# A change to a kernel

A Trainium2 kernel in raw Bass. Each change is traced through the code before it is run; then its result is given, and at the end why.

## The inputs

From the reference program:

~~~python
D_MODEL = 2048
BATCH = 1
SEQ = 256
DEPTH = 2
A_WIDTH = D_MODEL // 2
B_WIDTH = D_MODEL - A_WIDTH
A_GROUPS = 8
A_GROUP_DIM = A_WIDTH // A_GROUPS
CHUNK = 128
CONV_WIDTH = 3
ATTN_HEAD_DIM = 128
ATTN_HEADS = D_MODEL // ATTN_HEAD_DIM
DILATED_BRANCHES = ((128, 1), (512, 4), (2048, 16))
ATTN_BLOCK = 128
ROPE_THETA = 10000.0
FFN_DIM = 4 * D_MODEL
N_EVEN = (DEPTH + 1) // 2
N_ODD = DEPTH // 2
RMS_EPS = 1e-6
LN_EPS = 1e-5
ROPE_DIM = 64
Q_BLOCK = 128
NORM_EPS = 1e-6
NEG_INF = -1e30
DA_HEADS = 4
DA_QK_DIM = 64
DA_V_DIM = 128
DA_WIDTH = DA_HEADS * DA_V_DIM
DA_SUBLN_EPS = 1e-5
SW_HEADS = 16
SW_KV_HEADS = 2
SW_HEAD_DIM = 64
SW_WINDOW = 128
SW_WIDTH = SW_HEADS * SW_HEAD_DIM
SW_KV_WIDTH = SW_KV_HEADS * SW_HEAD_DIM
MLA_HEADS = 4
MLA_NOPE_DIM = 128
MLA_ROPE_DIM = 64
MLA_V_DIM = 128
MLA_Q_RANK = 512
MLA_KV_RANK = 512
MLA_WIDTH = MLA_HEADS * MLA_V_DIM
D_MIX = DA_WIDTH + SW_WIDTH + MLA_WIDTH
D_IN = 5952
_drawn_inputs = setup_inputs
def setup_inputs(seed=0):
    out = dict(first_inputs(seed))
    for name, value in second_inputs(seed + 1).items():
        if name != "x":
            out[name + "_2"] = value
    return out
def setup_inputs(seed=0):
    import zlib
    import numpy as np
    out = dict(_drawn_inputs(seed))
    spreads = {}
    factors = {'pre_norm_w_2': 3.189,
     'post_norm_w_2': 4.845,
     'diff_lambda_q1_2': 3.382,
     'diff_lambda_k1_2': 3.653,
     'diff_lambda_q2_2': 8.0,
     'diff_lambda_k2_2': 4.761,
     'diff_subln_w_2': 8.0,
     'sink_logits_2': 7.836,
     'mla_q_norm_w_2': 8.0,
     'mla_kv_norm_w_2': 8.0}
    for name, (base, spread) in spreads.items():
        noise = np.random.default_rng([zlib.crc32(name.encode()), seed]).standard_normal(out[name].shape)
        drawn = base * np.exp(spread * noise) if base else spread * noise
        out[name] = jnp.asarray(drawn.astype(out[name].dtype))
    for name, factor in factors.items():
        out[name] = (out[name] * factor).astype(out[name].dtype)
    return out
~~~

## The kernel

This version passes the check below. Parts that the changes do not touch are left out, as marked.

~~~python
import math
import numpy as np
import concourse.bass as bass
from concourse import mybir
from contextlib import ExitStack
F32 = mybir.dt.float32
F32R = mybir.dt.float32r
I32 = mybir.dt.int32
ACT = mybir.ActivationFunctionType
ALU = mybir.AluOpType
AXIS_X = mybir.AxisListType.X
P = 128
TOKENS = 256
TB = TOKENS // P
D = 2048
KB = D // P
UNITS = 16
LAYERS = 2
A_BLOCKS = 8
HEADS = 16
FFN_QUARTERS = 4
DA_HEADS, SW_BLOCKS, MLA_HEADS = 4, 8, 4
N_MIX0 = 5 * A_BLOCKS
N_OUT = KB
N_MLP = FFN_QUARTERS * 2 * KB
N_QKV = 3 * HEADS
# ... lines 27 to 30 left out
N_MLA = 2 * MLA_HEADS
N_LAYER2 = N_DA + N_KV + N_SW + N_LATENT + N_MLA + N_OUT
C_MIX0 = 0
C_OUT0 = C_MIX0 + N_MIX0
C_MLP0 = C_OUT0 + N_OUT
C_QKV = C_MLP0 + N_MLP
C_OUT1 = C_QKV + N_QKV
C_MLP1 = C_OUT1 + N_OUT
# ... lines 39 to 41 left out
LOADED = CHUNKS + AHEAD
NORM_EPS = 1e-6
LN_EPS = 1e-5
SUBLN_EPS = 1e-5
# ... lines 46 to 52 stand in the diff
NORMS = 6
G_PRE = 0
G_POST = G_PRE + NORMS * KB
CONV = G_POST + NORMS * KB
Q_NORM = CONV + 3 * A_BLOCKS
# ... lines 58 to 66 left out
def squares_post(n):
    return 2 * KB * n + KB
def build(nc, stream, x_t, columns, lambdas, w_spatial, b_spatial, positions, tables, out):
    ctx = ExitStack()
    with ctx:
        def sb(name, shape, dt=F32):
            return ctx.enter_context(nc.sbuf_tensor(name, shape, dt))
        sems = {}
        def sem(name):
            if name not in sems:
                sems[name] = ctx.enter_context(nc.semaphore(name))
            return sems[name]
        with nc.sbuf_tensor("raw", [P, 4, UNITS * P], F32) as raw:
            pass
        w_low = sb("w_low", [P, 4, UNITS * P], F32R)
        w_high = sb("w_high", [P, 4, UNITS * P], F32R)
        xs = sb("xs", [P, KB, 2, TOKENS], F32R)
        inner = sb("inner", [P, KB, 2, TOKENS], F32R)
        h = sb("h", [P, KB, TOKENS])
        with nc.sbuf_tensor("branch", [P, KB, TOKENS], F32) as branch:
            pass
        with nc.sbuf_tensor("latent", [P, 2 * LATENT, 2, TOKENS], F32R) as latent:
# ... lines 89 to 95 left out
        ident = consts[:, 0:P]
        ones = consts[:, P:2 * P]
# ... lines 98 to 102 left out
        rope2 = sb("rope2", [P, 2, TOKENS])
        rope_s = sb("rope_s", [P, 2, TOKENS])
        corr = sb("corr", [P, 2, TOKENS])
# ... lines 106 to 108 left out
        sq = sb("sq", [P, 2, TOKENS])
        sum_sq = sb("sum_sq", [P, TOKENS])
        step = sb("step", [P, 2, TOKENS])
        latent_sq = step
        head_sq = step[:, 0, :]
# ... lines 114 to 119 left out
        v_t = sb("v_t", [P, TOKENS])
        v_nat = sb("v_nat", [P, TB, P])
        kw_t = sb("kw_t", [P, TOKENS])
        vw_nat = sb("vw_nat", [P, TB, P])
        kr_t = sb("kr_t", [P, TOKENS])
        qr_t = kw_t
# ... lines 126 to 138 stand in the diff
        def denom(bank, t=None):
            return small[:, 4 + 2 * bank:6 + 2 * bank] if t is None else small[:, 4 + 2 * bank + t:5 + 2 * bank + t]
        def inverse(bank, t=None):
            return small[:, 8 + 2 * bank:10 + 2 * bank] if t is None else small[:, 8 + 2 * bank + t:9 + 2 * bank + t]
        def exp_sink(bank):
            return small[:, 12 + 2 * bank:14 + 2 * bank]
# ... lines 145 to 151 stand in the diff
        score = [psum_bank(f"score{i}") for i in range(2)]
        head_out = psum_bank("head_out")
        extra = psum_bank("extra")
        landed = [sem(f"landed_{s}") for s in range(4)]
        high_ready, low_ready = sem("high_ready"), sem("low_ready")
        product_done, corr_ready, summed = sem("product_done"), sem("corr_ready"), sem("summed")
        def dyn(t, i):
            return t[:, i] if isinstance(i, int) else t[:, bass.ds(i, 1)].rearrange("p a b -> p (a b)")
# ... lines 160 to 165 left out
        def column(i):
            return dyn_col(col, i)
        def latent_gain(l, i):
            return column((Q_NORM if i < LATENT else KV_NORM - LATENT) + i + LATENT * l)
        def at(value):
            return max(value, 0) if isinstance(value, int) else value
        block = ctx.enter_context(nc.Block())
        @block.sync
        def _(sp):
# ... lines 175 to 178 left out
            for part in range(4):
                b = part * KB // 4
                sp.dma_start(h[:, b:b + KB // 4, :], x_t[:, b:b + KB // 4, :]).then_inc(sem(f"x_landed_{part}"), 16)
# ... lines 182 to 190 left out
            with sp.Fori(1, LOADED // 4) as i:
                for s in range(4):
                    sp.wait_ge(product_done, 4 * i + (s - 3))
                    load(4 * i + s, s)
            for c in range(LOADED - LOADED % 4, LOADED):
                sp.wait_ge(product_done, c - 3)
                load(c, c % 4)
            for part in range(4):
                b = part * KB // 4
                sp.wait_ge(sem("h_ready"), KB * (NORMS - 1) + b + KB // 4)
# ... lines 201 to 203 left out
        def _(pe):
# ... lines 205 to 211 left out
            def product(c, s, x, units=UNITS, ready=None, hooks=None):
                pe.wait_ge(high_ready, c + 1)
                pe.wait_ge(summed, at(c - 3))
                first_of[0] = 0
                for kt in range(units):
                    if hooks and kt in hooks:
                        hooks[kt]()
                    if ready:
                        ready(kt)
                    high_unit(s, kt, x)
                pe.wait_ge(low_ready, c + 1)
# ... lines 223 to 232 stand in the diff
                    for s in range(3):
                        high_unit(s, kt, xs)
                        mm = low_unit(s, kt, xs, kt == KB - 1)
                        if kt == KB - 1:
                            mm.then_inc(product_done, 1)
            def product_early(c, split0, late, order=None, hooks=None):
                order = order or list(range(KB))
                early = KB - late
                first_of[0] = order[0]
                for s in range(3):
                    pe.wait_ge(high_ready, c + s + 1)
                    pe.wait_ge(summed, c + s - 3)
                    for i, kt in enumerate(order[:early]):
                        if hooks and early * s + i in hooks:
                            hooks[early * s + i]()
                        if s == 0:
                            pe.wait_ge(sem("inner_ready"), split0 + i + 1)
                        high_unit(s, kt, inner)
                for s in range(3):
                    for i, kt in enumerate(order[early:]):
                        if s == 0:
                            pe.wait_ge(sem("inner_ready"), split0 + early + i + 1)
                        high_unit(s, kt, inner)
                    pe.wait_ge(low_ready, c + s + 1)
# ... lines 257 to 281 stand in the diff
                pe.wait_ge(sem("prob_t_ready"), at(u - 1))
                for (lo, hi, t0) in ((0, P, 0), (P, COLS, P)):
                    for i, (q, k) in enumerate(pairs):
                        mm = nc.tensor.matmul(score[bank][:, lo:hi], q[:, t0:t0 + P], k[:, 0:hi - lo],
                                              start=(i == 0), stop=(i == len(pairs) - 1))
                mm.then_inc(sem("scores_done"), 1)
            def turn_prob(u, bank, count=1):
                pe.wait_ge(sem("prob_ready"), u + count)
                for lo, to in ((0, 0), (P, P), (2 * P, 2 * P)):
                    mm = nc.tensor.transpose(score[bank][:, to:to + P], prob[:, bank, lo:lo + P], ident)
                mm.then_inc(sem("prob_turned"), count)
            def turn_value(v, o):
                pe.wait_ge(sem("v_scaled"), v + 1)
                pe.wait_ge(sem("out_read"), at(o))
                for n in range(TB):
                    mm = nc.tensor.transpose(head_out[:, TOKENS + n * P:TOKENS + (n + 1) * P],
                                             v_t[:, n * P:(n + 1) * P], ident)
                mm.then_inc(sem("v_turned"), 1)
            def weigh(u, bank, values, o, v=None, part=(0, P), count=1, last=True):
                pe.wait_ge(sem("prob_t_ready"), u + count)
                if v is not None:
                    pe.wait_ge(sem("v_ready"), v + 1)
                pe.wait_ge(sem("out_read"), at(o))
                a, b = part
                nc.tensor.matmul(head_out[a:b, 0:TOKENS], values[:, 0, a:b], prob_t[:, bank, 0:TOKENS],
                                 start=True, stop=False, skip_group_check=True)
# ... lines 308 to 321 stand in the diff
                        product(c + 3, 3, xs, hooks={STAT_AT: lambda: stat_pre(n, n), SPREAD_AT: lambda: spread(r)})
                    with pe.Fori(int(first), KB // 4) as i:
                        for s in range(4):
                            product(c + 4 * i + s, s, xs)
# ... lines 326 to 337 stand in the diff
            product(2, 2, xs, hooks={12: lambda: stat_pre(0, 0)})
            def turn_av(j):
                pe.wait_ge(sem("av_gelu"), j + 1)
                pe.wait_ge(sem("av_copied"), at(j))
                for n in range(TB):
                    mm = nc.tensor.transpose(head_out[:, n * P:(n + 1) * P], (q_t, k_t)[j % 2][:, n * P:(n + 1) * P],
                                             ident)
                mm.then_inc(sem("av_turned"), 1)
# ... lines 346 to 351 left out
            def mix(j):
                pe.wait_ge(sem("av_staged"), j + 1)
                pe.wait_ge(sem("mix_read"), at(j))
                for n in range(TB):
                    mm = nc.tensor.matmul(head_out[:, n * P:(n + 1) * P], v_nat[:, n, :], dyn(spatial, j),
                                          start=True, stop=True, skip_group_check=True)
                mm.then_inc(sem("mix_done"), 1)
            def gating(j, first):
                c = A_BLOCKS + 4 * j
                product(c, 0, xs)
                if first:
                    turn_av(A_BLOCKS - 1)
                    pe.wait_ge(sem("spatial_ready"), 1)
                product(c + 1, 1, xs)
                product(c + 2, 2, xs)
                product(c + 3, 3, xs, hooks={12: lambda: mix(j)})
# ... lines 368 to 376 stand in the diff
                    pe.wait_ge(sem("rotated"), 2 * hd + 2)
                scores(hd, bank, [(q_t, k_t)], ready)
            def dilated(i, first):
# ... lines 380 to 402 left out
            dilated(0, True)
            with pe.Fori(1, HEADS // 4) as i:
                dilated(i, False)
# ... lines 406 to 415 stand in the diff
                stat_post(3 + l, r0 - 1)
                def diff_scores(hd):
                    def ready():
                        pe.wait_ge(sem("rotated"), rot0 + 2 * hd + 2)
                    for j in range(2):
                        a = j * (P // 2)
                        scores(u0 + 2 * hd + j, j, [(q_t[a:a + P // 2, :], k_t[a:a + P // 2, :])], ready)
# ... lines 423 to 429 stand in the diff
                def diff_weigh(hd):
                    weigh(u0 + 2 * hd, 0, v_nat, o0 + hd, v=v0 + hd, count=2)
                def differential(hd):
                    c = c0 + 4 * hd
                    product(c, 0, xs)
# ... lines 435 to 487 left out
                def latent_stat(i):
                    pe.wait_ge(sem("latent_squared"), 2 * LATENT * l + i + 1)
                    pe.wait_ge(sem("scale_ready"), 9 + 7 * l + i // LATENT)
                    for n in range(TB):
                        mm = nc.tensor.matmul(extra[:, TOKENS + n:TOKENS + n + 1], latent_sq[:, i % 2, n * P:(n + 1) * P],
                                              ones[:, 0:1], start=(i % LATENT == 0 and n == 0),
                                              stop=(i % LATENT == LATENT - 1), skip_group_check=True)
                    mm.then_inc(sem("latent_counted"), 1)
                c = c0 + N_DA + N_KV + N_SW
                for i in range(N_LATENT):
                    hooks = {1: {14: lambda: window_turns(SW_BLOCKS - 1)}, LATENT + 2: {4: lambda: spread(r0 + 5)}}
# ... lines 499 to 505 left out
                def latent_products(c, s, hd):
# ... lines 507 to 509 left out
                    pe.wait_ge(high_ready, c + 1)
                    pe.wait_ge(summed, c - 1 + int(hd == 0))
                    pe.wait_ge(sem("latent_ready"), 2 * LATENT * (l + 1))
                    for m in range(4):
                        for kt in range(LATENT):
                            w = w_high[:, s, (LATENT * m + kt) * P:(LATENT * m + kt + 1) * P]
                            for part in range(2):
                                nc.tensor.matmul(where[m], w, latent[:, base[m] + kt, part, :],
                                                 start=(m % 2 == 0 and kt == 0 and part == 0), stop=False,
                                                 skip_group_check=True)
                    pe.wait_ge(low_ready, c + 1)
                    for m in range(4):
                        for kt in range(LATENT):
                            w = w_low[:, s, (LATENT * m + kt) * P:(LATENT * m + kt + 1) * P]
                            mm = nc.tensor.matmul(where[m], w, latent[:, base[m] + kt, 0, :], start=False,
                                                  stop=(kt == LATENT - 1), skip_group_check=True)
                    mm.then_inc(product_done, 1)
# ... lines 527 to 538 left out
                for hd in range(MLA_HEADS):
                    hooks = {6: lambda: mla_scores(hd - 1)} if hd else {
                        4: lambda: latent_stat(N_LATENT - 2), 12: lambda: latent_stat(N_LATENT - 1)}
                    if hd > 1:
                        hooks[2] = lambda: mla_weigh(hd - 2)
                    product(c + 2 * hd, (2 * hd) % 4, xs, hooks=hooks)
                    if hd == 0:
                        spread(r0 + 6)
                    latent_products(c + 2 * hd + 1, (2 * hd + 1) % 4, hd)
# ... lines 548 to 554 stand in the diff
        @block.scalar
        def _(act):
            def high(c, s, units=UNITS):
                act.wait_ge(landed[s], (c - s) * 4 + 16)
                nc.scalar.activation(w_high[:, s, 0:units * P], raw[:, s, 0:units * P], ACT.Copy)\
                    .then_inc(high_ready, 1)
            def ahead(c, s, units=UNITS):
                high(c + AHEAD, (s + AHEAD) % 4, units)
            def corr_out(c, s):
# ... lines 564 to 569 stand in the diff
                nc.scalar.activation(sq[:, s % 2, :], src, ACT.Square).then_inc(sem("squared"), 1)
            def input_high(n, b):
                nc.scalar.activation(xs[:, b, 0, :], h[:, b, :], ACT.Copy,
                                     scale=column(G_PRE + KB * n + b)).then_inc(sem("xs_high"), 1)
            def norm_input(n, c):
                for b in range(KB):
                    act.wait_ge(sem("h_ready"), KB * (n - 1) + b + 1)
                    input_high(n, b)
                    square(h[:, b, :], squares_pre(n) + b, b, lambda: None)
                    if b == KB // 2:
                        high(c + 3, 3)
            def gain(m, b):
                act.wait_ge(sem("squared"), squares_post(m) + b + 1)
# ... lines 583 to 605 stand in the diff
                            j = 4 * i + s
                            c = c0 + 2 * KB * q + j
                            corr_out(c, s)
                            if not (first_four and s == 0):
                                ahead(c, s)
                            split_high(src0 + KB * q + j, j, s % 2)
                    if first:
# ... lines 613 to 632 stand in the diff
            def swap(rot, c, s, half):
                act.wait_ge(summed, c + 1)
                act.wait_ge(sem("rot_sin"), at(rot))
# ... lines 636 to 672 left out
            for j in range(A_BLOCKS):
# ... lines 674 to 676 left out
                act.wait_ge(sem("av_turned"), at(j - 1))
# ... lines 678 to 681 left out
            def gating(j, first):
                c = A_BLOCKS + 4 * j
                for s in range(4):
# ... lines 685 to 687 left out
                    if s == 3:
                        act.wait_ge(sem("au_scaled"), j + 1)
                        act.wait_ge(sem("source_ready"), at(2 * j))
# ... lines 691 to 693 left out
                    if s == 2:
                        split_high(2 * j, A_BLOCKS + j, 0)
                    if s == 3:
                        split_high(2 * j + 1, j, 1)
            gating(0, True)
            with act.Fori(1, A_BLOCKS) as j:
# ... lines 700 to 711 stand in the diff
                nc.scalar.activation(dyn2(inner, hd, 0), head_out[:, 0:TOKENS], ACT.Copy)\
                    .then_inc(sem("inner_high"), 1)
            def dilated(i, first):
# ... lines 715 to 742 left out
            with act.Fori(0, LAYERS) as l:
                c0, u0, o0, v0 = C_LAYER2 + N_LAYER2 * l, 16 + 28 * l, 16 + 16 * l, 16 + 9 * l
                rot0, gate0, src0, done0 = 32 + 22 * l, 16 * l, 144 + 16 * l, 16 + 24 * l
# ... lines 746 to 819 left out
                for i in range(N_LATENT):
# ... lines 821 to 825 left out
                    nc.scalar.activation(latent[:, i, 0, :], scaled[:, i % 2, :], ACT.Copy,
                                         scale=latent_gain(l, i)).then_inc(sem("latent_high"), 1)
# ... lines 828 to 857 left out
        def _(pool):
            def add_squares(k0, stats=None, count=KB):
                pool.wait_ge(sem("squared"), k0 + 2)
                pool.wait_ge(sem("square_added"), k0)
                if stats is not None:
                    pool.wait_ge(sem("stat_done"), stats)
                nc.gpsimd.tensor_tensor(sum_sq[:, :], sq[:, 0, :], sq[:, 1, :], ALU.add)\
                    .then_inc(sem("square_added"), 2)
                for b in range(2, count):
                    pool.wait_ge(sem("squared"), k0 + b + 1)
                    pool.wait_ge(sem("square_added"), k0 + b)
                    nc.gpsimd.tensor_tensor(sum_sq[:, :], sum_sq[:, :], sq[:, b % 2, :], ALU.add)\
# ... lines 870 to 875 stand in the diff
            pool.wait_ge(sem("half_set"), 1)
            add_squares(squares_pre(0))
            root(0)
            pool.wait_ge(sem("spatial_landed"), 16)
            nc.gpsimd.affine_select(out=spatial, in_=spatial, compare_op=ALU.is_ge, fill=0.0, base=0,
                                    pattern=[[0, A_BLOCKS], [1, P]], channel_multiplier=-1)\
# ... lines 882 to 898 left out
        def _(dve):
            V = nc.vector
            def low(c, s, units=UNITS):
                dve.wait_ge(high_ready, c + 1)
                V.tensor_tensor(w_low[:, s, 0:units * P], raw[:, s, 0:units * P], w_high[:, s, 0:units * P],
                                ALU.subtract).then_inc(low_ready, 1)
            def ahead(c, s, units=UNITS):
                low(c + AHEAD, (s + AHEAD) % 4, units)
            def sum_halves(c, s, to=None):
                dve.wait_ge(corr_ready, c + 1)
                V.tensor_tensor(y[:, s % 2, :] if to is None else to, acc[s][:, 0:TOKENS], corr[:, s % 2, :], ALU.add)\
                    .then_inc(summed, 1)
            def scale_by(to, c, s, scale, done):
                dve.wait_ge(summed, c + 1)
# ... lines 913 to 924 stand in the diff
                dve.wait_ge(sem("scale_ready"), copied + 1)
            def xs_low(n, b):
                dve.wait_ge(sem("xs_high"), KB * n + b + 1)
                V.scalar_tensor_tensor(out=xs[:, b, 1, :], in0=h[:, b, :], scalar=column(G_PRE + KB * n + b),
                                       in1=xs[:, b, 0, :], op0=ALU.mult, op1=ALU.subtract)\
# ... lines 930 to 953 stand in the diff
                    low(c + 3, 3)
            def norm_scale(r, sd, copied):
                mean(r, D, NORM_EPS, "stat_done", sd + 1)
                scale_out(r, copied, scale_pre[:, :])
            def split_low(split, b, s):
                dve.wait_ge(sem("inner_high"), split + 1)
# ... lines 960 to 974 stand in the diff
                        for s in range(4):
                            j = 4 * i + s
                            c = c0 + 2 * KB * q + j
                            up = up0 + KB * q + j
                            sum_halves(c, s)
                            scale_by(scaled[:, s % 2, :], c, s, scale_pre[:, :], "up_scaled")
                            dve.wait_ge(sem("up_scaled"), up + 1)
                            V.scalar_tensor_tensor(out=source[:, s % 2, :], in0=scaled[:, s % 2, :], scalar=0.0,
                                                   in1=scaled[:, s % 2, :], op0=ALU.max, op1=ALU.mult)\
                                .then_inc(sem("source_ready"), 1)
                            if not (first_four and s == 0):
                                ahead(c, s)
                            split_low(split0 + KB * q + j, j, s % 2)
                    if first:
# ... lines 989 to 1011 stand in the diff
                quarter(FFN_QUARTERS - 1, False, True)
            def rotate_cos(c, s, table):
                dve.wait_ge(summed, c + 1)
                V.tensor_tensor(scaled[:, 0, :], y[:, s % 2, :], table[:, 0, :], ALU.mult).then_inc(sem("rot_cos"), 1)
            def rotate(rot, cos, table, to, free):
                dve.wait_ge(sem("swapped_ready"), rot + 1)
                V.tensor_tensor(turned[:, :], swapped[:, :], table[:, 1, :], ALU.mult).then_inc(sem("rot_sin"), 1)
# ... lines 1019 to 1021 left out
                V.tensor_tensor(to[:, :], scaled[:, 0, :], turned[:, :], ALU.add).then_inc(sem("rotated"), 1)
            def mask_max(u, bank, mask, scale, neg_sink=None):
                dve.wait_ge(sem("scores_done"), u + 1)
                dve.wait_ge(sem("prob_turned"), at(u - 1))
                V.scalar_tensor_tensor(out=prob[:, bank, :], in0=score[bank][:, 0:COLS], scalar=scale, in1=mask,
                                       op0=ALU.mult, op1=ALU.add).then_inc(sem("masked"), 1)
# ... lines 1028 to 1035 left out
            def normalise(u, bank, sink=None):
                dve.wait_ge(sem("exp_ready"), 2 * u + 2)
                if sink is not None:
                    dve.wait_ge(sem("sink_ready"), sink + 1)
                    V.tensor_tensor(denom(bank), denom(bank), exp_sink(bank), ALU.add).then_inc(sem("sink_added"), 1)
# ... lines 1041 to 1053 left out
            for j in range(A_BLOCKS):
                sum_halves(j, j % 4)
                dve.wait_ge(sem("av_gelu"), at(j - 1))
                scale_by(scaled[:, j % 2, :], j, j, scale_pre[:, :], "av_scaled")
                ahead(j, j % 4)
            def gating(j, first):
# ... lines 1060 to 1063 left out
                if first:
                    dve.wait_ge(sem("av_copied"), A_BLOCKS)
# ... lines 1066 to 1072 left out
                    V.tensor_scalar(av_var, av_moments[:, 1:4:2], LN_EPS, None, ALU.add).then_inc(sem("av_var_ready"), 1)
# ... lines 1074 to 1080 left out
                V.tensor_tensor(conv_in[:, 2:], scaled[:, 1, :], v_t[:, :], ALU.mult).then_inc(sem("conv_in_ready"), 1)
# ... lines 1082 to 1084 left out
                for tap in (1, 2):
                    dve.wait_ge(sem("tap"), 3 * j + tap)
                    V.scalar_tensor_tensor(out=q_t[:, :], in0=conv_in[:, tap:tap + TOKENS],
                                           scalar=column(CONV + A_BLOCKS * tap + j), in1=q_t[:, :],
                                           op0=ALU.mult, op1=ALU.add).then_inc(sem("tap"), 1)
                ahead(c + 1, 1)
                dve.wait_ge(sem("mix_done"), at(j))
# ... lines 1092 to 1100 left out
                V.tensor_tensor(source[:, 0, :], scaled[:, 0, :], q_t[:, :], ALU.mult).then_inc(sem("source_ready"), 1)
# ... lines 1102 to 1112 left out
                V.tensor_tensor(source[:, 1, :], k_t[:, :], turned[:, :], ALU.mult).then_inc(sem("source_ready"), 1)
# ... lines 1114 to 1132 left out
            for i, (turn, shift) in enumerate(((0.25, math.pi / 2), (0.0, 0.0))):
# ... lines 1134 to 1142 left out
                V.tensor_scalar(rope2[:, i, :], rope2[:, i, :], -limit, None, ALU.max).then_inc(sem("angle_ready"), 1)
# ... lines 1144 to 1148 left out
            V.tensor_reduce(lam_dot, tanh_g[:, :].rearrange("p (i f) -> p i f", f=64), AXIS_X, ALU.add)\
                .then_inc(sem("dots_ready"), 1)
            V.tensor_scalar(neg_sinks, col[:, SINK:SINK + 16 * LAYERS], -1.0, None, ALU.mult).then_inc(sem("sinks_ready"), 1)
            V.tensor_tensor(subln_gain, col[:, SUBLN:SUBLN + LAYERS], col[:, LAM_INIT + LAYERS:LAM_INIT + 2 * LAYERS],
                            ALU.mult).then_inc(sem("gains_ready"), 1)
# ... lines 1154 to 1159 left out
            dve.wait_ge(sem("lam_exp_ready"), 1)
            link(V.tensor_tensor(lam, lam_exp[:, 0:2 * LAYERS:2], lam_exp[:, 1:2 * LAYERS:2], ALU.subtract))
            link(V.tensor_tensor(lam, lam, col[:, LAM_INIT:LAM_INIT + LAYERS], ALU.add))
            dve.wait_ge(sem("sine_ready"), 2)
# ... lines 1164 to 1210 left out
            with dve.Fori(0, LAYERS) as l:
                c0, u0, o0, v0, r0 = C_LAYER2 + N_LAYER2 * l, 16 + 28 * l, 16 + 16 * l, 16 + 9 * l, 8 + 8 * l
                rot0, gate0, split0, done0, sd0 = 32 + 22 * l, 16 * l, 160 + 16 * l, 16 + 24 * l, 4 + 5 * l
# ... lines 1214 to 1408 left out
def weight_stream(w_in_ab, w_out_ab, w_qkv, w_o, w_up, w_down, w_in_2, w_uq_2, w_ukv_2, w_out_2):
    stream = np.zeros((LOADED, P, UNITS, P), np.float32)
    at = [0]
# ... lines 1412 to 1414 left out
    def blocks(w, first, count=1, width=P):
# ... lines 1416 to 1418 left out
    width = A_BLOCKS * P
    blocks(w, width, A_BLOCKS)
    for j in range(A_BLOCKS):
        for part in (3, 4, 2, 0):
# ... lines 1423 to 1430 left out
        for part in range(3):
# ... lines 1432 to 1435 left out
    for layer in range(LAYERS):
# ... lines 1437 to 1457 left out
        order = list(range(512))
# ... lines 1459 to 1483 left out
def shape_tables():
# ... lines 1485 to 1490 left out
    parts = [np.eye(P), np.ones((P, P))]
# ... lines 1492 to 1525 left out
~~~

## The check

Each version is built for the chip and then run in the instruction-level simulator with its race detector on. The run must end, and the outputs must be finite and agree with the reference within bounds. A version can fail by a data race, a semaphore race, a deadlock, NaN or inf, wrong values, a read of memory that it has not written, or a refusal by the build. The simulator fills memory that was never written with NaN and refuses most reads of bytes that still belong to an earlier tile.

## Change 1, to the kernel above

~~~diff
--- before.py
+++ after.py
@@ -46,7 +46,7 @@
 MASKED = -1e30
 NORM_GROUPS = [(0, 1), (1, 1)] + [(b, 2) for b in range(2, KB, 2)]
 FIRST_SPLITS = [2, 8]
-STAT_AT, SPREAD_AT = 0, 8
+STAT_AT, SPREAD_AT = 4, 12
 LATE = 4
 LATENT = 4
 COLS = 3 * P
@@ -126,13 +126,12 @@
         gate = sb("gate", [P, TOKENS])
         tanh_g = sb("tanh_g", [P, TOKENS])
         normed = source[:, 1, :]
-        diag = sb("diag", [P, TOKENS])
         prob = sb("prob", [P, 2, COLS])
         prob_t = sb("prob_t", [P, 2, COLS])
         conv_in = prob[:, 0, 0:TOKENS + 2]
         bn = prob[:, 1, 0:TB * 12].rearrange("p (n k f) -> p n k f", n=TB, k=2)
         lam_vectors = prob_t[:, :, 0:256]
-        small = sb("small", [P, 72])
+        small = sb("small", [P, 74])
         minus_half = sb("minus_half", [P, TB])
         def neg_max(bank, t=None):
             return small[:, 2 * bank:2 * bank + 2] if t is None else small[:, 2 * bank + t:2 * bank + t + 1]
@@ -145,7 +144,7 @@
         mean_of, root_of = small[:, 16:18], small[:, 18:20]
         av_moments, av_var, av_root = small[:, 20:24], small[:, 24:26], small[:, 26:28]
         lam_dot, lam_exp, lam = small[:, 28:32], small[:, 32:36], small[:, 36:38]
-        subln_gain, neg_sinks = small[:, 38:40], small[:, 40:72]
+        subln_gain, neg_sinks, unused = small[:, 38:40], small[:, 40:72], small[:, 72:74]
         def psum_bank(name):
             return ctx.enter_context(nc.psum_tensor(name, [P, 512], F32))
         acc = [psum_bank(f"acc{i}") for i in range(4)]
@@ -223,10 +222,25 @@
                 for kt in range(units):
                     mm = low_unit(s, kt, x, kt == units - 1)
                 mm.then_inc(product_done, 1)
+            def product_last(c, s, x, m):
+                whole = acc[s][:, 0:TOKENS]
+                pe.wait_ge(high_ready, c + 1)
+                pe.wait_ge(summed, c - 3)
+                for kt in range(KB):
+                    for part in range(2):
+                        nc.tensor.matmul(whole, w_high[:, s, kt * P:(kt + 1) * P], x[:, kt, part, :],
+                                         start=(kt == 0 and part == 0), stop=False)
+                pe.wait_ge(sem("square_added"), squares_post(m) + KB - 1)
+                column_sums(sum_sq[:, :], True, False)
+                pe.wait_ge(low_ready, c + 1)
+                for kt in range(KB):
+                    mm = nc.tensor.matmul(whole, w_low[:, s, kt * P:(kt + 1) * P], x[:, kt, 0, :],
+                                          start=False, stop=(kt == KB - 1))
+                mm.then_inc(product_done, 1)
             def product_first(c, n):
                 pe.wait_ge(high_ready, c + 3)
                 pe.wait_ge(low_ready, c + 3)
-                pe.wait_ge(summed, at(c))
+                pe.wait_ge(summed, c - 1)
                 first_of[0] = 0
                 for kt in range(KB):
                     pe.wait_ge(sem("xs_ready"), KB * n + kt + 1)
@@ -257,25 +271,26 @@
                     for kt in range(KB):
                         mm = low_unit(s, kt, inner, kt == KB - 1)
                     mm.then_inc(product_done, 1)
-            def sum_over_features(parts, done):
-                for i, part in enumerate(parts):
-                    for n in range(TB):
-                        mm = nc.tensor.matmul(extra[:, TOKENS + n:TOKENS + n + 1], part[:, n * P:(n + 1) * P],
-                                              ones[:, 0:1], start=(i == 0 and n == 0), stop=(i == len(parts) - 1),
-                                              skip_group_check=True)
-                mm.then_inc(sem(done), 1)
+            def column_sums(part, first, last):
+                for n in range(TB):
+                    mm = nc.tensor.matmul(extra[:, TOKENS + n:TOKENS + n + 1], part[:, n * P:(n + 1) * P],
+                                          ones[:, 0:1], start=(first and n == 0), stop=last, skip_group_check=True)
+                return mm
+            def sum_over_features(part, done):
+                column_sums(part, True, True).then_inc(sem(done), 1)
             def spread(r):
-                pe.wait_ge(sem("diag_ready"), r + 1)
-                nc.tensor.matmul(extra[:, 0:TOKENS], ones, diag[:, :], start=True, stop=True)\
-                    .then_inc(sem("spread_done"), 1)
+                pe.wait_ge(sem("root_ready"), r + 1)
+                for n in range(TB):
+                    mm = nc.tensor.matmul(extra[:, n * P:(n + 1) * P], root_of[:, n:n + 1].to_broadcast([P, P]), ident,
+                                          start=True, stop=True, skip_group_check=True)
+                mm.then_inc(sem("spread_done"), 1)
             def stat_pre(n, copied):
                 pe.wait_ge(sem("scale_ready"), at(copied))
                 pe.wait_ge(sem("square_added"), squares_pre(n) + KB)
-                sum_over_features([sum_sq[:, :]], "stat_done")
+                sum_over_features(sum_sq[:, :], "stat_done")
             def stat_post(m, r):
-                pe.wait_ge(sem("square_added"), squares_post(m) + KB - 1)
                 pe.wait_ge(sem("squared"), squares_post(m) + KB)
-                sum_over_features([sum_sq[:, :], sq[:, 1, :]], "square_added")
+                column_sums(sq[:, 1, :], False, True).then_inc(sem("square_added"), 1)
                 spread(r)
             def scores(u, bank, pairs, q_ready):
                 q_ready()
@@ -308,14 +323,19 @@
                 mm = nc.tensor.matmul(head_out[a:b, P:TOKENS], values[:, 1, a:b], prob_t[:, bank, TOKENS:COLS],
                                       start=False, stop=True, skip_group_check=True)
                 mm.then_inc(sem("head_done"), 1)
-            def out_section(c0, split0, late, order=None, hooks=None):
+            def last_products(c, m):
+                for s in range(3):
+                    product(c + s, s, inner)
+                product_last(c + 3, 3, inner, m)
+            def out_section(c0, split0, late, m, order=None, hooks=None):
                 product_early(c0, split0, late, order, hooks)
                 product(c0 + 3, 3, inner)
-                with pe.Fori(1, KB // 4) as i:
+                with pe.Fori(1, KB // 4 - 1) as i:
                     for s in range(4):
                         product(c0 + 4 * i + s, s, inner)
-            def mlp_section(c0, split0, n, r):
-                def quarter(q, first):
+                last_products(c0 + KB - 4, m)
+            def mlp_section(c0, split0, n, r, m):
+                def quarter(q, first, last):
                     c = c0 + 2 * KB * q
                     if first:
                         product_first(c, n)
@@ -326,12 +346,15 @@
                     c = c + KB
                     product_early(c, split0 + KB * q, LATE)
                     product(c + 3, 3, inner)
-                    with pe.Fori(1, KB // 4) as i:
+                    with pe.Fori(1, KB // 4 - int(last)) as i:
                         for s in range(4):
                             product(c + 4 * i + s, s, inner)
-                quarter(0, True)
-                with pe.Fori(1, FFN_QUARTERS) as q:
-                    quarter(q, False)
+                    if last:
+                        last_products(c + KB - 4, m)
+                quarter(0, True, False)
+                with pe.Fori(1, FFN_QUARTERS - 1) as q:
+                    quarter(q, False, False)
+                quarter(FFN_QUARTERS - 1, False, True)
             product(0, 0, xs, ready=lambda kt: pe.wait_ge(sem("xs_ready"), kt + 1))
             product(1, 1, xs)
             pe.wait_ge(sem("tables_landed"), 16)
@@ -368,9 +391,9 @@
             gating(0, True)
             with pe.Fori(1, A_BLOCKS) as j:
                 gating(j, False)
-            out_section(C_OUT0, 0, 2, order=[b for j in range(A_BLOCKS) for b in (A_BLOCKS + j, j)])
+            out_section(C_OUT0, 0, 2, 0, order=[b for j in range(A_BLOCKS) for b in (A_BLOCKS + j, j)])
             stat_post(0, 1)
-            mlp_section(C_MLP0, 16, 1, 2)
+            mlp_section(C_MLP0, 16, 1, 2, 1)
             stat_post(1, 3)
             def dilated_scores(hd, bank):
                 def ready():
@@ -406,10 +429,10 @@
             def last_dilated_turns():
                 turn_value(HEADS - 1, HEADS - 1)
                 turn_prob(HEADS - 1, 1)
-            out_section(C_OUT1, 80, 1, hooks={
+            out_section(C_OUT1, 80, 1, 2, hooks={
                 10: last_dilated_turns, 24: lambda: weigh(HEADS - 1, 1, v_nat, HEADS - 1, v=HEADS - 1)})
             stat_post(2, 5)
-            mlp_section(C_MLP1, 96, 3, 6)
+            mlp_section(C_MLP1, 96, 3, 6, 3)
             with pe.Fori(0, LAYERS) as l:
                 c0, u0, o0, v0, r0 = C_LAYER2 + N_LAYER2 * l, 16 + 28 * l, 16 + 16 * l, 16 + 9 * l, 8 + 8 * l
                 rot0 = 32 + 22 * l
@@ -423,7 +446,7 @@
                 def diff_stat(hd):
                     pe.wait_ge(sem("head_squared"), DA_HEADS * l + hd + 1)
                     pe.wait_ge(sem("scale_ready"), 5 + 7 * l + hd)
-                    sum_over_features([head_sq], "stat_done")
+                    sum_over_features(head_sq, "stat_done")
                 def diff_turns(hd):
                     turn_value(v0 + hd, o0 + hd)
                     turn_prob(u0 + 2 * hd, 0, count=2)
@@ -548,7 +571,7 @@
                     if hd:
                         mla_turns(hd - 1)
                 hd = MLA_HEADS - 1
-                out_section(c + N_MLA, 160 + KB * l, 2, hooks={
+                out_section(c + N_MLA, 160 + KB * l, 2, 4 + l, hooks={
                     2: lambda: mla_weigh(hd - 1), 6: lambda: mla_scores(hd), 34: lambda: mla_turns(hd),
                     41: lambda: mla_weigh(hd)})
             stat_post(NORMS - 1, 23)
@@ -564,6 +587,9 @@
                 act.wait_ge(product_done, c + 1)
                 act.wait_ge(summed, at(c - 1))
                 nc.scalar.activation(corr[:, s % 2, :], acc[s][:, TOKENS:], ACT.Copy).then_inc(corr_ready, 1)
+            def corr_skipped(c):
+                act.wait_ge(summed, c - 1)
+                nc.scalar.activation(corr[:, 1, 0:TB], acc[3][:, 0:TB], ACT.Copy).then_inc(corr_ready, 1)
             def square(src, k, s, ready):
                 ready()
                 act.wait_ge(sem("square_added"), at(k - 1))
@@ -583,23 +609,30 @@
                 nc.scalar.activation(dyn(branch, b), dyn(branch, b), ACT.Copy, scale=column(G_POST + KB * m + b))\
                     .then_inc(sem("gained"), 1)
             def out_section(c0, m):
-                def four(i):
+                def one(i, s):
+                    c = c0 + 4 * i + s
+                    corr_out(c, s)
+                    ahead(c, s)
+                    square(dyn(branch, 4 * i + s), squares_post(m) + 4 * i + s, s,
+                           lambda: act.wait_ge(summed, c + 1))
+                    gain(m, 4 * i + s)
+                def last(b, s):
+                    ahead(c0 + b, s)
+                    square(acc[s][:, 0:TOKENS], squares_post(m) + b, s,
+                           lambda: act.wait_ge(product_done, c0 + b + 1))
+                    nc.scalar.activation(branch[:, b, :], acc[s][:, 0:TOKENS], ACT.Copy,
+                                         scale=column(G_POST + KB * m + b)).then_inc(sem("gained"), 1)
+                    corr_skipped(c0 + b)
+                with act.Fori(0, KB // 4 - 1) as i:
                     for s in range(4):
-                        c = c0 + 4 * i + s
-                        corr_out(c, s)
-                        if s < 3:
-                            ahead(c, s)
-                        square(dyn(branch, 4 * i + s), squares_post(m) + 4 * i + s, s,
-                               lambda: act.wait_ge(summed, c + 1))
-                        if s == 3:
-                            ahead(c, s)
-                        gain(m, 4 * i + s)
-                with act.Fori(0, KB // 4) as i:
-                    four(i)
+                        one(i, s)
+                for s in range(3):
+                    one(KB // 4 - 1, s)
+                last(KB - 1, 3)
             def split_high(src, b, s):
                 act.wait_ge(sem("source_ready"), src + 1)
                 nc.scalar.activation(dyn2(inner, b, 0), source[:, s, :], ACT.Copy).then_inc(sem("inner_high"), 1)
-            def mlp_section(c0, src0, m):
+            def mlp_section(c0, src0, m, after_first=None):
                 def quarter(q, first, last):
                     def up_four(i, first_four):
                         for s in range(4):
@@ -613,20 +646,29 @@
                         up_four(0, True)
                     with act.Fori(int(first), KB // 4) as i:
                         up_four(i, False)
-                    with act.Fori(0, KB // 4) as i:
+                    def one(i, s):
+                        b = 4 * i + s
+                        c = c0 + 2 * KB * q + KB + b
+                        corr_out(c, s)
+                        ahead(c, s)
+                        if last:
+                            square(dyn(branch, b), squares_post(m) + b, s,
+                                   lambda: act.wait_ge(sem("down_added"), 3 * KB * (m // 2) + 2 * KB + b + 1))
+                            gain(m, b)
+                    with act.Fori(0, KB // 4 - int(last)) as i:
                         for s in range(4):
-                            b = 4 * i + s
-                            c = c0 + 2 * KB * q + KB + b
-                            corr_out(c, s)
-                            if s < 3 or not last:
-                                ahead(c, s)
-                            if last:
-                                square(dyn(branch, b), squares_post(m) + b, s,
-                                       lambda: act.wait_ge(sem("down_added"), 3 * KB * (m // 2) + 2 * KB + b + 1))
-                                if s == 3:
-                                    ahead(c, s)
-                                gain(m, b)
+                            one(i, s)
+                    if last:
+                        for s in range(3):
+                            one(KB // 4 - 1, s)
+                        c = c0 + 2 * KB * q + 2 * KB - 1
+                        ahead(c, 3)
+                        square(branch[:, KB - 1, :], squares_post(m) + KB - 1, 3, lambda: act.wait_ge(sem("down_added"), 3 * KB * (m // 2) + 3 * KB))
+                        gain(m, KB - 1)
+                        corr_skipped(c)
                 quarter(0, True, False)
+                if after_first:
+                    after_first()
                 with act.Fori(1, FFN_QUARTERS - 1) as q:
                     quarter(q, False, False)
                 quarter(FFN_QUARTERS - 1, False, True)
@@ -700,12 +742,13 @@
                 gating(j, False)
             out_section(C_OUT0, 0)
             norm_input(1, C_MLP0)
-            for i in range(2):
-                act.wait_ge(sem("angle_ready"), i + 1)
-                nc.scalar.activation(rope2[:, i, :], rope2[:, i, :], ACT.Sin).then_inc(sem("sine_ready"), 1)
-            act.wait_ge(sem("dots_ready"), 1)
-            nc.scalar.activation(lam_exp, lam_dot, ACT.Exp).then_inc(sem("lam_exp_ready"), 1)
-            mlp_section(C_MLP0, 16, 1)
+            def tables_and_lambdas():
+                for i in range(2):
+                    act.wait_ge(sem("angle_ready"), i + 1)
+                    nc.scalar.activation(rope2[:, i, :], rope2[:, i, :], ACT.Sin).then_inc(sem("sine_ready"), 1)
+                act.wait_ge(sem("dots_ready"), 1)
+                nc.scalar.activation(lam_exp, lam_dot, ACT.Exp).then_inc(sem("lam_exp_ready"), 1)
+            mlp_section(C_MLP0, 16, 1, tables_and_lambdas)
             norm_input(2, C_QKV)
             def head_high(hd):
                 act.wait_ge(sem("head_done"), hd + 1)
@@ -870,6 +913,7 @@
                         .then_inc(sem("square_added"), 1)
             def root(r):
                 pool.wait_ge(sem("mean_ready"), r + 1)
+                pool.wait_ge(sem("spread_done"), at(r))
                 nc.gpsimd.tensor_tensor(root_of, mean_of, minus_half[:, :], ALU.pow).then_inc(sem("root_ready"), 1)
             nc.gpsimd.memset(minus_half[:, :], -0.5).then_inc(sem("half_set"), 1)
             nc.gpsimd.memset(conv_in[:, 0:2], 0.0).then_inc(sem("pad_set"), 1)
@@ -913,12 +957,9 @@
                 V.tensor_tensor(to, y[:, s % 2, :], scale, ALU.mult).then_inc(sem(done), 1)
             def mean(r, count, eps, stat_sem, value):
                 dve.wait_ge(sem(stat_sem), value)
+                dve.wait_ge(sem("root_ready"), at(r))
                 V.tensor_scalar(mean_of, extra[:, TOKENS:TOKENS + TB], 1.0 / count, eps, ALU.mult, ALU.add)\
                     .then_inc(sem("mean_ready"), 1)
-                dve.wait_ge(sem("root_ready"), r + 1)
-                for n in range(TB):
-                    op = V.tensor_scalar(diag[:, n * P:(n + 1) * P], ident, root_of[:, n:n + 1], None, ALU.mult)
-                op.then_inc(sem("diag_ready"), 1)
             def scale_out(r, copied, to):
                 dve.wait_ge(sem("spread_done"), r + 1)
                 V.tensor_copy(to, extra[:, 0:TOKENS]).then_inc(sem("scale_ready"), 1)
@@ -930,24 +971,25 @@
                     .then_inc(sem("xs_ready"), 1)
             def norm(m, n, r, c):
                 mean(r, D, NORM_EPS, "square_added", squares_post(m) + KB)
-                if c is not None:
-                    low(c + 2, 2)
                 dve.wait_ge(sem("spread_done"), r + 1)
                 late = []
-                for b, width in NORM_GROUPS:
+                for i, (b, width) in enumerate(NORM_GROUPS):
                     scale = extra[:, 0:TOKENS].unsqueeze(1).to_broadcast([P, width, TOKENS])
+                    stepped = score[i % 2][:, 0:width * TOKENS].rearrange("p (a t) -> p a t", a=width)
                     dve.wait_ge(sem("gained"), KB * m + b + width)
-                    dve.wait_ge(sem("h_ready"), at(KB * m + b))
-                    V.tensor_tensor(step[:, 0:width, :], branch[:, b:b + width, :], scale, ALU.mult)\
+                    V.tensor_tensor(stepped, branch[:, b:b + width, :], scale, ALU.mult)\
                         .then_inc(sem("step_ready"), width)
                     if late:
                         xs_low(n, late.pop(0))
                     dve.wait_ge(sem("step_ready"), KB * m + b + width)
-                    V.tensor_tensor(h[:, b:b + width, :], h[:, b:b + width, :], step[:, 0:width, :], ALU.add)\
+                    V.tensor_tensor(h[:, b:b + width, :], h[:, b:b + width, :], stepped, ALU.add)\
                         .then_inc(sem("h_ready"), width)
                     for i in late:
                         xs_low(n, i)
                     late = list(range(b, b + width)) if c is not None else []
+                if c is not None:
+                    dve.wait_ge(summed, c - 1)
+                    V.tensor_copy(unused, acc[3][:, 0:TB]).then_inc(summed, 1)
                 for i in late:
                     xs_low(n, i)
                 if c is not None:
@@ -960,15 +1002,16 @@
                 V.tensor_tensor(dyn2(inner, b, 1), source[:, s, :], dyn2(inner, b, 0), ALU.subtract)\
                     .then_inc(sem("inner_ready"), 1)
             def out_section(c0):
-                def four(i, last):
+                def one(i, s):
+                    c = c0 + 4 * i + s
+                    sum_halves(c, s, dyn(branch, 4 * i + s))
+                    ahead(c, s)
+                with dve.Fori(0, KB // 4 - 1) as i:
                     for s in range(4):
-                        c = c0 + 4 * i + s
-                        sum_halves(c, s, dyn(branch, 4 * i + s))
-                        if s < 3 or not last:
-                            ahead(c, s)
-                with dve.Fori(0, KB // 4 - 1) as i:
-                    four(i, False)
-                four(KB // 4 - 1, True)
+                        one(i, s)
+                for s in range(3):
+                    one(KB // 4 - 1, s)
+                ahead(c0 + KB - 1, 3)
             def mlp_section(c0, split0, up0):
                 def quarter(q, first, last):
                     def up_four(i, first_four):
@@ -989,23 +1032,28 @@
                         up_four(0, True)
                     with dve.Fori(int(first), KB // 4) as i:
                         up_four(i, False)
-                    def four(i, last_four):
+                    def one(i, s):
+                        b = 4 * i + s
+                        c = c0 + 2 * KB * q + KB + b
+                        if first:
+                            sum_halves(c, s, dyn(branch, b))
+                        else:
+                            sum_halves(c, s)
+                            dve.wait_ge(summed, c + 1)
+                            V.tensor_tensor(dyn(branch, b), dyn(branch, b), y[:, s % 2, :], ALU.add)\
+                                .then_inc(sem("down_added"), 1)
+                        ahead(c, s)
+                    with dve.Fori(0, KB // 4 - int(last)) as i:
                         for s in range(4):
-                            b = 4 * i + s
-                            c = c0 + 2 * KB * q + KB + b
-                            if first:
-                                sum_halves(c, s, dyn(branch, b))
-                            else:
-                                sum_halves(c, s)
-                                dve.wait_ge(summed, c + 1)
-                                V.tensor_tensor(dyn(branch, b), dyn(branch, b), y[:, s % 2, :], ALU.add)\
-                                    .then_inc(sem("down_added"), 1)
-                            if not (last_four and s == 3):
-                                ahead(c, s)
-                    with dve.Fori(0, KB // 4 - int(last)) as i:
-                        four(i, False)
+                            one(i, s)
                     if last:
-                        four(KB // 4 - 1, True)
+                        for s in range(3):
+                            one(KB // 4 - 1, s)
+                        c = c0 + 2 * KB * q + 2 * KB - 1
+                        ahead(c, 3)
+                        dve.wait_ge(product_done, c + 1)
+                        V.tensor_tensor(branch[:, KB - 1, :], branch[:, KB - 1, :], acc[3][:, 0:TOKENS], ALU.add)\
+                            .then_inc(sem("down_added"), 1)
                 quarter(0, True, False)
                 with dve.Fori(1, FFN_QUARTERS - 1) as q:
                     quarter(q, False, False)
~~~

### Trace

1. Diff, hunk by hunk.
   - `STAT_AT, SPREAD_AT` become 4 and 12.
   - `diag` is removed; `small` grows to 74 columns, and `unused` names columns 72:74.
   - New `product_last`: acc[3] columns 0:256, `extra` columns 256:258, `sum_sq`. `product_first` waits `summed` at c-1.
   - `column_sums`; `spread` uses `root_of` broadcast; `stat_post` adds only `sq[:, 1, :]`.
   - PE sections end in `last_products`; the last MLP quarter is split off; callers pass m.
   - ACT: `corr_skipped`, `last`, the MLP tail, and `tables_and_lambdas` moved after quarter 0.
   - Pool: `root` waits `spread_done`. DVE: `mean` waits `root_ready`, and the diag operations go.
   - DVE `norm`: step values go to `score[i % 2]`; a copy of acc[3] increments `summed`; `low(c + 2, 2)` leaves. DVE tails handle the last chunk without `sum_halves`.

2. Hooks at kt 4 and 12 of 16 units are both reached by `if hooks and kt in hooks`. The statistic still precedes the spread. They only come later, so no producer gains a dependency. `small` ends at 74 columns and `unused` is 72:74, within it; SBUF use falls by `diag`.

3. Does `product_last` compute the same sum? `whole` takes high x part 0, high x part 1 and low x part 0, one start at kt 0 part 0, and stop at kt 15. Those are the terms otherwise split over the two halves of the bank and joined by `sum_halves`. The bank's previous user is chunk c-4, covered by `pe.wait_ge(summed, c - 3)`. The `column_sums` in the middle go to `extra`, another bank, so their start cannot clear acc[3]'s bits.

4. Written bits in `extra`. The first `column_sums(sum_sq, True, False)` starts at n=0, clearing the bank's bits. Column 257 finds its bit clear and overwrites. `stat_post` then adds `sq[:, 1, :]` with start False to both columns. Can a start fall in between? `product_last` is the last product, and the next PE calls are `stat_post` and then its `spread`. In the loop, `stat_post(3 + l, r0 - 1)` opens the next iteration. No start intervenes. The Trainium skill's PSUM page says a start clears bits and not data, so the second start in `spread` leaves the first half's finished values alone.

5. Does `spread` produce the right matrix? Stationary `root_of[:, n:n+1]` broadcast gives lhsT[k, m] = root[k]; against `ident`, out[m, j] = root[j]. That equals ones times diag. Both operands are fp32 in SBUF, and the output is 128 fp32 columns. `root_of` is written by Pool before `root_ready` reaches r+1, which PE awaits. Its overwrite waits `spread_done` at r, meaning spreads 0..r-1 ended. `mean_of` is overwritten after `root_ready` at r, when root r-1 has read it. `extra` is read by `mean` before the root that releases the spread.

6. Could `product_last` hang on its new wait? It needs `squares_post(m) + 15`, which are squares 0..14 added by Pool. Square 14 needs ACT `one(3, 2)`: product 14, finished before `product_last` began; `ahead`, whose load waits `product_done` of its chunk minus 3, already met; `summed` (in the MLP `down_added`), from DVE `one(3, 2)`; and `square_added` at base+13, from Pool. None needs chunk 15. The `sq[1]` buffer of square 15 is freed when square 13 is added: `square_added` at k-1 = base+14. No cycle.

7. Weight slots in the tails. For last chunk L, ACT `last` writes w_high slot 2 for chunk L+3. Its former chunk L-1 ended, since `corr_out` of L-1 awaited `product_done` L. DVE's `ahead(c0 + KB - 1, 3)` follows `sum_halves` of L-1. With c = L+1, this is the `low(c + 2, 2)` taken out of `norm`, so `product_first` still finds `low_ready` c+3. After the very last section, `LOADED = CHUNKS + AHEAD` covers the chunk, and ACT issues its high.

8. Counts of `corr_ready` and `summed`. For L, ACT increments `corr_ready` in `corr_skipped`, and DVE increments `summed` in `norm`; each has one increment per chunk. MLP 0: down chunk 15 of quarter 3 has no `sum_halves`, then the norm copy brings `summed` to c. `product_first` reuses banks 0..2 of chunks c-4..c-2, which needs c-1, as written. Chunk c+3 reuses acc[3] and waits `summed` c, after the copy; the copy depends on no new product. The final norm has c None and no later product waits. `corr[:, 1]` was last read for chunk L-2, L-2's sum being count L-1, the awaited value ("act.wait_ge(summed, c - 1)", its c being L).

9. Can PE overwrite acc[3] while `corr_skipped` reads it? Chunk c+3 waits `high_ready` c+4, incremented by `high(c + 3, 3)` in `norm_input`, behind `corr_skipped` on ACT. The PSUM page says the ScalarE queue is strict FIFO. Closed for PE.

10. Do ACT's and DVE's reads of acc[3] meet? No wait on `corr_ready` joins `corr_skipped` and the norm copy, but `xs_high` does: before the copy DVE runs `xs_low` for blocks 0 to 13, whose `xs_high` counts ACT raises in `norm_input`, behind `corr_skipped`. The page says reads by two engines on one bank and quadrant collide if simultaneous. `corr_skipped` directly follows the operation that increments `gained` to 16; DVE, after that count, still performs a 512-column multiply, a wait on it and a 512-column add. Both reads are harmless for data. With the `xs_high` waits the pair is ordered.

11. The remaining tail reads. In `out_section`, ACT's square and gain read acc[3] after `product_done` L+1, with DVE off that bank until `gained` 16. In the MLP, DVE adds acc[3] after `product_done`, then ACT waits `down_added` 3*KB*(m//2)+48: 16 each from quarters 1, 2 and 3, matching. Only then does `corr_skipped` read.

12. `norm` in PSUM. Groups (0,1), (1,1), (2,2) and on use banks score0, score1, score0; width 2 is 512 fp32, exactly one bank. The multiply has one PSUM input (`extra`), the add one (`stepped`). Is score0 rewritten by group 2 before group 0's add has read it? The multiply of group 1 comes after that add on the in-order DVE, and its `step_ready` is awaited before group 2 issues. Inner `for i in late` rebinds i, but `stepped` is set earlier in each trip and enumerate restores i. PE's earlier score users fed `inner`, hence finished; later `scores` wait on `rotated`, issued by DVE after the norm.

13. ACT's Sin and lambda Exp now follow quarter 0 of MLP 0. Could DVE await `lam_exp_ready` or `sine_ready` before its own quarter 0? Then ACT would await DVE's sums and both would stop. The two DVE waits are printed, but the position of DVE's MLP 0 call is left out (lines 1154 to 1159, or beyond). Undecided; no printed line shows the bad order.

14. Weighing: arithmetic, banks, bits and counts all close. The riskiest new access is the norm's bank reuse in score, closed by `dve.wait_ge(sem("step_ready"), KB * m + b + width)`. The residue is the unseen order against `tables_and_lambdas`, a possible deadlock. The forecast is a pass.

Verdict before the run: it passes the check (chance of passing: 75 in 100).

### Result

The version passed the check.

## Why change 1 passed

A near version deadlocked:

~~~text
DeadlockException: Deadlock detected!
simulate(): machine quiescent with 18 timeline(s) still parked — deadlock:
  core 0 I-13248: parked on SemWait { wait: SyncWait { sync_type: semaphore, id: 135, ant_name: Some("squared"), wait_mode: sem_ge_imm, wait_value: Some(50), wait_reg: None }, receive_overhead_ns: 8 }
  core 0 I-14216: parked on SemWait { wait: SyncWait { sync_type: semaphore, id: 107, ant_name: Some("corr_ready"), wait_mode: sem_ge_imm, wait_value: Some(57), wait_reg: None }, receive_overhead_ns: 7 }
[cut]
~~~

From that version to this one:

~~~diff
--- before.py
+++ after.py
@@ -588,4 +588,7 @@
                 act.wait_ge(summed, at(c - 1))
                 nc.scalar.activation(corr[:, s % 2, :], acc[s][:, TOKENS:], ACT.Copy).then_inc(corr_ready, 1)
+            def corr_skipped(c):
+                act.wait_ge(summed, c - 1)
+                nc.scalar.activation(corr[:, 1, 0:TB], acc[3][:, 0:TB], ACT.Copy).then_inc(corr_ready, 1)
             def square(src, k, s, ready):
                 ready()
@@ -620,4 +623,5 @@
                     nc.scalar.activation(branch[:, b, :], acc[s][:, 0:TOKENS], ACT.Copy,
                                          scale=column(G_POST + KB * m + b)).then_inc(sem("gained"), 1)
+                    corr_skipped(c0 + b)
                 with act.Fori(0, KB // 4 - 1) as i:
                     for s in range(4):
@@ -662,4 +666,5 @@
                         square(branch[:, KB - 1, :], squares_post(m) + KB - 1, 3, lambda: act.wait_ge(sem("down_added"), 3 * KB * (m // 2) + 3 * KB))
                         gain(m, KB - 1)
+                        corr_skipped(c)
                 quarter(0, True, False)
                 if after_first:
~~~

The place where it could most easily have broken is the running count of `corr_ready`. `sum_halves` waits `corr_ready` at `c + 1`, an absolute count, so every chunk that a later wait counts past must add one. Chunk 15 of each output section no longer has a `corr_out` or a `sum_halves`. Two lines replace their increments: `corr_skipped` raises `corr_ready`, and `V.tensor_copy(unused, acc[3][:, 0:TB]).then_inc(summed, 1)` raises `summed`, except in the final norm, whose c is None.

The near version lacks only the definition and the two calls of `corr_skipped`. `C_OUT0` is 40 and `N_OUT` 16, so the skipped chunk is 55 and `C_MLP0` is 56. `sum_halves` of chunk 56 needs 57. With chunk 55 missing, `corr_out` of chunk 56 brings the count only to 56. That matches I-14216, "parked on" `corr_ready` with `wait_value: Some(57)`.

I-13248 waits for `squared` at 50. This is `k0 + 2` with k0 = `squares_post(1)` = 48, likely Pool's `add_squares` waiting for MLP 0's output behind the stopped DVE.

The rule comes from the code and agrees with the message: an absolute count needs one increment per chunk, skipped ones included, wherever a later wait counts past that chunk.

The trace in hindsight. The forecast was right. Step 8 decided it: one `corr_ready` and one `summed` per chunk, the count the near version lost. 

Steps 7 and 8 take the chunk distance `AHEAD` as 3 and the norm's c as the next section's first chunk; both definitions stand in left-out lines, though `low(c + 2, 2)` agrees. Step 6 takes Pool's post-norm call from left-out lines. Step 13 left the place of DVE's MLP 0 call open; the pass settles that no deadlock follows from it. Step 10's pair of acc[3] reads drew no complaint from the simulator: the `xs_high` waits in the norm put the copy behind `corr_skipped`.

To carry over. When a chunk's usual correction and sum are dropped in a kernel whose waits use absolute chunk counts, check that each semaphore those operations incremented still gets its one increment for that chunk, wherever a later wait counts past it.
